# A change to a kernel

A Trainium2 kernel in Tile for eight cores. Each change is traced through the code before it is run; then its result is given, and at the end why.

## The inputs

From the reference program:

~~~python
D_MODEL = 1024
BATCH = 1
SEQ = 512
DEPTH = 1
HEAD_DIM = 64
NSA_HEADS = D_MODEL // 2 // HEAD_DIM
NSA_KV_GROUPS = 2
CMP_BLOCK = 32
CMP_STRIDE = 16
CMP_HIDDEN = 256
SEL_BLOCK = 64
SEL_TOPN = 16
NSA_WINDOW = 512
SWA_HEADS = D_MODEL // 2 // HEAD_DIM
SWA_KV_HEADS = 2
SWA_WINDOW = 128
REL_BUCKETS = 32
REL_MAX_DIST = 128
MEM_LEN = 256
XATTN_HEADS = 4
XATTN_HEAD_DIM = D_MODEL // XATTN_HEADS
D_FF = ((8 * D_MODEL // 3 + 127) // 128) * 128
NSA_WIDTH = NSA_HEADS * HEAD_DIM
NSA_KV_WIDTH = NSA_KV_GROUPS * HEAD_DIM
SWA_WIDTH = SWA_HEADS * HEAD_DIM
SWA_KV_WIDTH = SWA_KV_HEADS * HEAD_DIM
IN_WIDTH = NSA_WIDTH + 6 * NSA_KV_WIDTH + 3 * NSA_HEADS + SWA_WIDTH + 2 * SWA_KV_WIDTH + 2 * D_MODEL
Q_BLOCK = 128
EPS = 1e-6
NEG_INF = -1e30
FORCE = 1e4
kernel_name = 'hybrid_nsa_swa_sink_macaron_layer'
~~~

The reference program's inputs, by name, type and shape, before any split over the cores:

~~~text
x: bfloat16 [1, 512, 1024]
mem: bfloat16 [1, 256, 1024]
norm_ffn1: bfloat16 [1, 1024]
w1_gate: bfloat16 [1, 1024, 2816]
w1_up: bfloat16 [1, 1024, 2816]
w1_down: bfloat16 [1, 2816, 1024]
norm_mix: bfloat16 [1, 1024]
w_in: bfloat16 [1, 1024, 4120]
cmp_pe_k: bfloat16 [1, 32, 64]
cmp_w1_k: bfloat16 [1, 2048, 256]
cmp_w2_k: bfloat16 [1, 256, 64]
cmp_pe_v: bfloat16 [1, 32, 64]
cmp_w1_v: bfloat16 [1, 2048, 256]
cmp_w2_v: bfloat16 [1, 256, 64]
attn_sinks: bfloat16 [1, 8]
rel_bias: bfloat16 [32, 16]
w_up_a: bfloat16 [1, 512, 1024]
w_up_b: bfloat16 [1, 512, 1024]
w_out: bfloat16 [1, 1024, 1024]
norm_xattn: bfloat16 [1, 1024]
norm_mem: bfloat16 [1, 1024]
w_xq: bfloat16 [1, 1024, 1024]
w_xkv: bfloat16 [1, 1024, 2048]
w_xo: bfloat16 [1, 1024, 1024]
norm_ffn2: bfloat16 [1, 1024]
w2_gate: bfloat16 [1, 1024, 2816]
w2_up: bfloat16 [1, 1024, 2816]
w2_down: bfloat16 [1, 2816, 1024]
norm_final: bfloat16 [1024]
~~~

## The kernel

This version passes the check below. Parts that the changes do not touch are left out, as marked.

~~~python
import math
from contextlib import ExitStack
import numpy as np
import ml_dtypes
import concourse.bass as bass
from concourse import mybir
BF = mybir.dt.bfloat16
F32 = mybir.dt.float32
H = mybir.dt.float16
ACT = mybir.ActivationFunctionType
ALU = mybir.AluOpType
AX = mybir.AxisListType
GROUPS = [list(range(8))]
ALL = ("core_a", "core_b", "hbm")
D = 1024
# ... lines 16 to 32 left out
def _bucket(d):
    d = np.maximum(d, 0)
    dm = np.maximum(d, 1).astype(np.float32)
    large = 16 + (np.log(dm / np.float32(16)) / np.float32(math.log(8.0)) * 16).astype(np.int32)
    large = np.minimum(large, 31)
    return np.where(d < 16, d, large)
def _tables():
# ... lines 40 to 49 left out
    sel = np.zeros((128, 3, 2, 4), np.float32)
    for h in range(4):
        sel[rows // 32 == h, :, :, h] = 1.0
    cv = np.zeros((8, 128, 2), np.float32)
    for c in range(8):
        for half in range(2):
            tok = 8 * (half * 32 + rows % 32) + c
            cv[c, :, half] = tok >= 31
    rep = np.zeros((128, 2, 128), np.float32)
    for half in range(2):
        rep[half * 32 + rows % 32, half, rows] = 1.0
    cst = np.concatenate([np.eye(128), np.kron(np.eye(4), np.eye(32)[::-1]), rep.reshape(128, 256), sel.reshape(128, 24)], axis=1)
    return one.reshape(8, 33, 2 * TABW).astype(bf), cst.astype(bf), cv.astype(bf)
def kernel(tc, ins, outs, dbg=None):
    nc = tc.nc
    V, A, PE, G, SP = nc.vector, nc.scalar, nc.tensor, nc.gpsimd, nc.sync
# ... lines 66 to 72 left out
    with ExitStack() as es:
        es.enter_context(tc.manual_schedule())
        sb = es.enter_context(tc.sbuf_pool(name="sb", bufs=1))
        wk = es.enter_context(tc.sbuf_pool(name="wk", bufs=2))
        dr = es.enter_context(tc.tile_pool(name="dr", bufs=1, space=bass.MemoryType.DRAM))
        pp = es.enter_context(tc.psum_pool(name="pp", bufs=6))
        pt = es.enter_context(tc.psum_pool(name="pt", bufs=2))
        def S(name, shape, dt=BF, tag=None, bufs=1):
            return sb.tile(shape, dt, name=name, tag=tag or name, bufs=bufs)
        def PS(shape, dt=F32):
            return pp.tile(shape, dt, name="ps", tag="ps")
        def PT(shape, dt=BF):
            return pt.tile(shape, dt, name="pst", tag="pst")
        def preload(f):
            A.preload_act_table(f)
# ... lines 88 to 94 left out
        A.dma_start(out=rows1[:], in_=ins["norm_ffn1"][0].rearrange("(k p) -> k p", p=128))
        A.dma_start(out=cst[:, 0:128], in_=cst_d[:, 0:128])
        ident, idrev, rep, sel = cst[:, 0:128], cst[:, 128:256], cst[0:64, 256:512], cst[:, 512:536]
# ... lines 98 to 113 left out
        preload(ACT.Sqrt)
# ... lines 115 to 130 left out
        xo_own = S("xown", [32, 2, D])
# ... lines 132 to 134 left out
        cval = S("cval", [128, 2])
        SP.dma_start(out=cval[:], in_=cv_d[bass.ds(pid, 1), :, :].squeeze(0))
# ... lines 137 to 140 left out
        wAB = S("wAB", [128, 8, 1280], tag="r1")
        wC = S("wC", [128, 8, 792])
        wkv = S("wkv", [128, 8, 2, 128])
        SP.dma_start(out=wAB[:, :, 512:1280], in_=win[:, :, 512:1280])
        SP.dma_start(out=wC[:, :, 536:792], in_=win[:, :, 1816:2072])
# ... lines 146 to 157 left out
        idh = S("idh", [128, 128], H)
# ... lines 159 to 162 left out
        sinkf = S("sinkf", [128, 2], F32)
        nsink = S("nsink", [128, 2], F32)
        kcS = S("kcS", [128, 2, 2, 64], H)
        def warm(n):
            ps = PT([128, 512], F32)
            for _ in range(n):
# ... lines 169 to 172 left out
        for _ in range(8):
# ... lines 174 to 176 left out
        def sumsq(tiles, ss, t0):
            for t, xx in enumerate(tiles):
                junk = S(f"jk{nf[0]}{t0}{t}", [128, D], tag=f"jk{t % 2}")
                if t % 2 == 0:
                    A.activation(junk[:], xx, ACT.Square, accum_out=ss[:, t0 + t:t0 + t + 1])
                else:
                    V.scalar_tensor_tensor(junk[:], xx, 1.0, xx, ALU.mult, ALU.mult, accum_out=ss[:, t0 + t:t0 + t + 1])
        def rdiag(ss, n, nt):
            rt = S(f"rt{n}", [128, nt], F32)
            A.activation(rt[:], ss[:], ACT.Sqrt, bias=epst[:], scale=1.0 / D)
            rr = S(f"rr{n}", [128, nt], F32)
            V.reciprocal(rr[:], rt[:])
            dg = [wk.tile([128, 128], H, name=f"dg{t}", tag=f"dg{t}", bufs=1) for t in range(nt)]
            for t in range(nt):
                V.tensor_scalar(dg[t][:], ident, rr[:, t:t + 1], None, ALU.mult)
# ... lines 192 to 199 left out
        def xpose(a):
            for t in range(2):
                pv, pa = PS([128, NV, 128], BF), PS([128, 8 - NV, 128], BF)
# ... lines 203 to 205 left out
                V.tensor_tensor(hv[:, 0:NV], pv[:].rearrange("p k (q r) -> p k q r", r=4),
                                g1F[:, 0:NV].unsqueeze(2).unsqueeze(3).to_broadcast([128, NV, 32, 4]), ALU.mult)
                for ft in range(NV, 8):
                    A.activation(hv[:, ft], pa[:, ft - NV, :].rearrange("p (q r) -> p q r", r=4), ACT.Copy, scale=g1F[:, ft:ft + 1])
        sizes = [128, 128, 96]
        act = [None, None]
        def gate_up(wg, wu, mov, ms, hooks=()):
            pg = {m: PS([128, 2, 256]) for m in ms}
            for k in range(8):
                if k >= 2 and k - 2 < len(hooks):
                    hooks[k - 2]()
                for m in ms:
                    for j, wt in enumerate((wg, wu)):
                        PE.matmul(pg[m][:sizes[m], j, :], wt[:, k, 128 * m:128 * m + sizes[m]], mov(k),
                                  start=(k == 0 and j == 0), stop=(k == 7), skip_group_check=True)
            return pg
        def silu(a, pg, ms, rb=None):
            zts, sgs = {}, {}
            for m in ms:
                z = sizes[m]
                sgs[m] = wk.tile([128, 256], H, name="sg", tag="sg", bufs=3)
                gate = pg[m][:z, 0, :]
                if rb is not None:
                    zts[m] = wk.tile([128, 2, 256], H, name="zt", tag="zt", bufs=3)
                    V.tensor_tensor(zts[m][:z], pg[m][:z], rb[:z].unsqueeze(1).to_broadcast([z, 2, 256]), ALU.mult)
                    gate = zts[m][:z, 0, :]
                A.activation(sgs[m][:z], gate, ACT.Silu)
            for m in ms:
                z = sizes[m]
                up = pg[m][:z, 1, :] if rb is None else zts[m][:z, 1, :]
                V.scalar_tensor_tensor(act[a][:z, m, :], up, 0.5 / FS, sgs[m][:z], ALU.mult, ALU.mult)
        def down_mm(a, wd, fts):
            pss = [PS([128, 2, 256]) for _ in range(len(fts) // 2)]
            for ks in ((0, 1), (2,)):
                for n, ft in enumerate(fts):
                    for kk in ks:
                        PE.matmul(pss[n // 2][:, n % 2, :], wd[:sizes[kk], kk, 128 * ft:128 * ft + 128], act[a][:sizes[kk], kk, :],
                                  start=(kk == 0 and n % 2 == 0), stop=(kk == 2), skip_group_check=True)
            return pss
        def down_out(part, pss, fts):
            for n, ps in enumerate(pss):
                dst = part[:, :, fts[2 * n]:fts[2 * n] + 2, :].rearrange("p s f i -> p f s i")
                src = ps[:].rearrange("p f (s i) -> p f s i", s=8)
                if n % 2 == 0:
                    A.copy(dst, src)
                else:
                    V.tensor_copy(dst, src)
        def a2a(cc, recv, part, n):
            return cc.remote_dma_broadcast_einops(recv, part[:].rearrange("p s f i -> p s (f i)"),
                                                  remote_sem=cc.sems[n], rearrange="R p S f -> S p R f")
        def new_act(i):
            for a in range(2):
                act[a] = S(f"act{i}{a}", [128, 3, 256], H, tag=f"act{a}")
            return [S(f"part{i}_{a}", [128, 8, 8, 32], H, tag=f"part{a}") for a in range(2)]
        class norm:
            def __init__(self, n, xs, Wd):
                self.Wd = Wd
                gc = gcol(n)
                sq = wk.tile([128, 8, Wd], BF, name="sq", tag="sq", bufs=1)
                self.xg = wk.tile([128, 8, Wd], F32, name="xg", tag="xg", bufs=1)
                self.sq = sq
                for p in range(2):
                    A.activation(sq[:, 4 * p:4 * p + 4, :], xs[p], ACT.Square)
                for p in (1, 0):
                    sl = slice(4 * p, 4 * p + 4)
                    V.tensor_tensor(self.xg[:, sl, :], xs[p], gc[:, sl].unsqueeze(2).to_broadcast([128, 4, Wd]), ALU.mult)
            def mm(self):
                self.ps = PS([128, self.Wd])
                for k in range(8):
                    PE.matmul(self.ps[:], ones[:], self.sq[:, k, :], start=(k == 0), stop=(k == 7))
            def post(self, nxt, dsts):
                rt = wk.tile([128, self.Wd], F32, name="frt", tag="frt")
                A.activation(rt[:], self.ps[:], ACT.Sqrt, bias=epst[:], scale=1.0 / D)
                if nxt is not None:
                    preload(nxt)
                rr = wk.tile([128, self.Wd], F32, name="frr", tag="frr")
                V.reciprocal(rr[:], rt[:])
                for dst, fs, ts in dsts:
                    nf_, nt_ = fs.stop - fs.start, ts.stop - ts.start
                    V.tensor_tensor(dst, self.xg[:, fs, ts], rr[:, ts].unsqueeze(1).to_broadcast([128, nf_, nt_]), ALU.mult)
        def halves(t):
            return [t[:, 0:4, :], t[:, 4:8, :]]
        def rsum(recv, first=None):
            out = []
            for p in range(2):
                ps = PS([128, 4, 32])
                if first is not None:
                    for f4 in range(4):
                        ft = 4 * p + f4
                        PE.matmul(ps[:, f4, :], first[:, 128 * ft:128 * ft + 128], ident[0:32, 0:32],
                                  start=(f4 == 0), stop=False, skip_group_check=True)
                out.append(ps)
            for p in range(2):
                for r in range(8):
                    PE.matmul(out[p][:].rearrange("p f i -> p (f i)"), id32[:], recv[:, r, 128 * p:128 * p + 128],
                              start=(first is None and r == 0), stop=(r == 7), skip_group_check=True)
# ... lines 302 to 309 left out
        def mid_consts():
            gps = PT([128, 44])
            PE.transpose(gps[:], rows[:], ident[0:44, 0:44])
            V.tensor_copy(idh[:], ident)
            V.tensor_scalar(id32[:], ident, FS, None, ALU.mult)
            V.tensor_copy(gT[:], gps[:])
            V.tensor_copy(gF[:], gps[:, 0:40])
            V.tensor_copy(kcS[:, :, :, 62], gT[:, 40:44].rearrange("p (j m) -> p j m", j=2))
            V.memset(kcS[:, :, :, 63], 0.0)
            V.tensor_copy(sinkf[:], sink_bf[:])
            V.tensor_copy(relp[:].rearrange("p (w h g) -> p w h g", w=2, h=4), relaug[:].rearrange("p (w g h) -> p w h g", w=2, g=2))
            V.tensor_scalar(nsink[:], sinkf[:], -1.0, None, ALU.mult)
# ... lines 322 to 335 left out
        rrb = S("rrb", [128, 2, 256], F32, tag="kmg")
        def stats(a):
            sumsq([xa[a][:, t, :] for t in range(2)], ss0, 2 * a)
        def stats0():
            stats(1)
            dgs.extend(rdiag(ss0, 0, 4))
            preload(ACT.Silu)
        def spread0():
            psr = PT([128, 4, 128], F32)
            for t in range(4):
                PE.matmul(psr[:, t, :], onesh[:], dgs[t][:], start=True, stop=True, skip_group_check=True)
# ... lines 347 to 357 left out
        ka = S("ka", [128, 2, 8, 160], H)
        va = S("va", [128, 4, 384], H)
        h2 = S("h2", [128, 2, 8, 32], H, tag="hh", bufs=2)
        x1 = S("x1", [128, 8, 64], F32, tag="xr", bufs=2)
        kmg = S("kmg", [128, 8, 128], H)
        cols = [(wAB, 512), (wAB, 640), (wAB, 768), (wAB, 1024), (wC, 536)]
        big = S("big", [128, 7168], H, tag="w2")
        hB = big[:, 0:4096].rearrange("p (a r f) -> p a r f", a=2, r=8)
        cB = big[:, 4096:6144].rearrange("p (r f) -> p r f", r=8)
        gall = big[:, 6144:7168].rearrange("p (r f) -> p r f", r=8)
        if True:
            es_c = ExitStack()
            cc = es_c.enter_context(tc.collective(replica_groups=GROUPS, shared_outs=[rvt[:], ka[:], va[:], big[:]], sems=10))
            inc = [None] * 10
# ... lines 372 to 374 left out
            inc[0] = a2a(cc, rvt[:, 0], part[0], 0)
            cc.wait_inc(cc.sems[0], inc[0], acquire=[rvt[:, 0]])
            fence(rvt[0:1, 0, 7, 0:8])
            for j in range(2):
                SP.dma_start(out=wkv[:, :, j, :],
# ... lines 380 to 385 left out
            bias_load()
            SP.dma_start(out=wC[:, 0:4, 0:536], in_=win[:, 0:4, 1280:1816])
            preload(ACT.Sqrt)
            def kvproj(a):
                psk = PS([128, 5, 32])
                for j, (wt, c0) in enumerate(cols):
                    for k in range(8):
                        PE.matmul(psk[:, j, :], wt[:, k, c0:c0 + 128], h2[:, a, k, :], start=(k == 0), stop=(k == 7))
                kown = wk.tile([128, 160], H, name="kown", tag="kown")
                V.tensor_copy(kown[:], psk[:].rearrange("p j i -> p (j i)"))
                inc[2 + 2 * a] = cc.remote_dma_broadcast_einops(ka[:, a], kown[:], remote_sem=cc.sems[2 + 2 * a], repeat="R p f -> S p R f")
                psv = PS([32, 384])
                for j, (wt, c0) in enumerate([(wAB, 896), (wAB, 1152), (wC, 664)]):
                    for k in range(8):
                        PE.matmul(psv[:, 128 * j:128 * j + 128], h2[:, a, k, :], wt[:, k, c0:c0 + 128], start=(k == 0), stop=(k == 7))
                vown = wk.tile([32, 384], H, name="vown", tag="vown")
                A.copy(vown[:], psv[:])
                inc[3 + 2 * a] = cc.remote_dma_broadcast_einops(va[:, 2 * a:2 * a + 2, :], vown[:], remote_sem=cc.sems[3 + 2 * a],
                                                                repeat="R (a i) c -> S (i R) a c", sizes={"i": 16, "a": 2})
            def h2dst(a):
                return [(h2[:, a, 4 * p:4 * p + 4, :], slice(4 * p, 4 * p + 4), slice(0, 32)) for p in range(2)]
            ps1 = rsum(rvt[:, 0], xo_own[:, 0, :])
            n0 = norm(1, [ps1[0][:], ps1[1][:]], 32)
            for p in range(2):
                V.tensor_copy(x1[:, 4 * p:4 * p + 4, 0:32], ps1[p][:])
            pss = down_mm(1, w1d, (0, 1, 2, 3))
            down_out(part[1], pss, (0, 1, 2, 3))
            n0.mm()
            n0.post(None, h2dst(0))
            pss = down_mm(1, w1d, (4, 5, 6, 7))
            down_out(part[1], pss, (4, 5, 6, 7))
            inc[1] = a2a(cc, rvt[:, 1], part[1], 1)
            cc.wait_inc(cc.sems[1], inc[1], acquire=[rvt[:, 1]])
            kvproj(0)
            dg3 = rdiag(ss3, 3, 2)
            memT = S("memT", [128, 8, 256], H)
            for ft in range(8):
                ps = PS([128, 256])
                for t in range(2):
                    PE.matmul(ps[:, 128 * t:128 * t + 128], memt[t][:, 128 * ft:128 * ft + 128], dg3[t][:], start=True, stop=True)
                if ft % 2:
                    A.activation(memT[:, ft, :], ps[:], ACT.Copy, scale=gcol(3)[:, ft:ft + 1])
                else:
                    V.tensor_scalar(memT[:, ft, :], ps[:], gcol(3)[:, ft:ft + 1], None, ALU.mult)
            fence(rvt[0:1, 1, 7, 0:8])
            SP.dma_start(out=wC[:, 4:8, 0:536], in_=win[:, 4:8, 1280:1816])
            for hh in range(2):
# ... lines 433 to 459 stand in the diff
            psq = PS([128, 4, 64])
            for m in range(4):
                for g in range(2):
                    for k in range(8):
# ... lines 464 to 477 stand in the diff
            SP.dma_start(out=cw1[:, j], in_=W[f"cmp_w1_{k}"].rearrange("(m p) n -> p m n", p=128))
            SP.dma_start(out=cw2[:, j], in_=W[f"cmp_w2_{k}"].rearrange("(m p) n -> p m n", p=128))
        fence(ka[0:1, 1, 7, 0:8])
        wGs = S("wGs", [128, 8, 2, 128])
        for j in range(2):
            SP.dma_start(out=wGs[:, :, j, :],
                         in_=W["w_in"][:, 2072 + D * j:2072 + D * j + D].rearrange("(k p) (c n) -> c p k n", p=128, c=8)[bass.ds(pid, 1)].squeeze(0))
        late = []
        def pace(dst, src, probe):
            SP.dma_start(out=dst, in_=src)
            late.append(probe)
            if len(late) >= 2:
                fence(late[-2])
        wup = S("wup", [128, 2, 4, D], tag="r1")
        for j, k in ((1, "w_up_b"), (0, "w_up_a")):
            for hh in range(2):
                pace(wup[:, j, 2 * hh:2 * hh + 2], fmaj(k)[:, 2 * hh:2 * hh + 2], wup[0:1, j, 2 * hh:2 * hh + 1, 0:8])
        wout = S("wout", [128, 8, D], tag="w1")
        wxq = S("wxq", [128, 8, D])
        wxo = S("wxo", [128, 8, D])
        for wt, k in ((wout, "w_out"), (wxq, "w_xq"), (wxo, "w_xo")):
            for hh in range(2):
                pace(wt[:, 4 * hh:4 * hh + 4, :], fmaj(k)[:, 4 * hh:4 * hh + 4, :], wt[0:1, 4 * hh:4 * hh + 1, 0:8])
        w2g, w2u, w2d = ffn_w(2, "w2")
        for hh in range(2):
            gu_load(2, w2g, w2u, hh)
        down_load(2, w2d)
        def lin(wt, kk, src, order=None):
            out = [PS([128, 4, 64]) for _ in range(2)]
            for k0 in range(0, kk, 4):
                for m in range(8):
                    for k in range(k0, k0 + 4):
                        PE.matmul(out[m // 4][:, m % 4, :], wt[:, k, 128 * m:128 * m + 128], src[:, k, :],
                                  start=(k == 0 and m % 4 == 0), stop=(k == kk - 1), skip_group_check=True)
            return out
        oTa = S("oTa", [128, 4, 64], H)
        oTb = S("oTb", [128, 4, 64], H)
        kcT = S("kcT", [128, 31], H)
        vc = S("vc", [31, 2, 64], H)
        NMT = S("nmt", [128, 4, 4], F32)
        DEN = S("dent", [128, 4, 4], F32)
        SCT = S("sct", [128, 4, 4], F32)
        def kview(g, j, k0, k1):
            for h in range(2):
                i0, i1 = max(k0 // 8, 32 * h) - 32 * h, min(k1 // 8, 32 * h + 32) - 32 * h
                if i0 < i1:
                    yield 256 * h + 8 * i0 - k0, 8 * (i1 - i0), ka[64 * g:64 * g + 64, h, :, 32 * j + i0:32 * j + i1].rearrange("p r i -> p i r")
        def stage1(u):
            br, half, g = u
            hg = 2 * half + g
            q, kj, k0 = (qb, 4, KB0[half]) if br == 3 else (qa, 1 + br, 0)
            n = NK[half] - k0
            ps = PS([128, 512])
            PE.matmul(ps[:, :n], idrev, bias[br == 3][g][:, 512 - n:512], start=True, stop=False, skip_group_check=True)
            for o, w, kv in kview(g, kj, k0, NK[half]):
                PE.matmul(ps[:, o:o + w], q[64 * g:64 * g + 64, half].rearrange("p m i -> p (m i)"), kv, start=False, stop=True,
                          skip_group_check=True)
            nm = NMT[:, hg, br:br + 1]
            V.tensor_reduce(nm, ps[:, :n], AX.X, ALU.max, negate=True)
            if br == 3:
                V.tensor_tensor(nm, nm, nsink[:, g:g + 1], ALU.min)
            P = wk.tile([128, 512], H, name="P", tag="P", bufs=3)
            A.activation(P[:, :n], ps[:, :n], ACT.Exp, bias=nm, accum_out=DEN[:, hg, br:br + 1])
            return P, n
        def stage2(u, P, n):
            nb = (n + 127) // 128
            w = min(n, 128)
            tp = PT([128, 4, 128], H)
            for b in range(nb):
                PE.transpose(tp[:w, b, :], P[:, 128 * b:128 * b + w], idh[:])
            pT = wk.tile([128, 4, 128], H, name="pT", tag="pT", bufs=3)
            if u[0] == 3:
                A.copy(pT[:w, :nb, :], tp[:w, :nb, :])
            else:
                V.tensor_copy(pT[:w, :nb, :], tp[:w, :nb, :])
            return pT, nb
        def stage3(u, pT, nb, oo):
            br, half, g = u
            for b in range(nb):
                if br == 0:
                    n = 15 if half == 0 else 31
                    PE.matmul(oo, pT[:n, b, :], vc[:n, g, :], start=True, stop=True, skip_group_check=True)
                else:
                    kb, c0 = {1: (0, 0), 2: (0, 128), 3: (KB0[half] // 128, 256)}[br]
                    PE.matmul(oo, pT[:, b, :], va[:, kb + b, c0 + 64 * g:c0 + 64 * g + 64], start=(b == 0), stop=(b == nb - 1),
                              skip_group_check=True)
        def finish(o16, half, g, oT):
# ... lines 565 to 666 stand in the diff
                PE.matmul(psc[64 * g:64 * g + 64, :], cw2[:, 0, ht, :], hid[:, ht, g, :], start=(ht == 0), stop=(ht == 1))
        V.tensor_scalar(kcT[:], psc[:], 0.5, None, ALU.mult)
        psw = PS([31, 2, 64])
        for g in range(2):
# ... lines 671 to 688 stand in the diff
            b0 = 512 - NK[half] + 31
            for g in range(2):
                PE.matmul(psC[g][:, half, :n], idrev, bias[0][g][:, b0:b0 + 16 * (n - 1) + 1:16], start=True, stop=False, skip_group_check=True)
                PE.matmul(psC[g][:, half, :n], qa[64 * g:64 * g + 64, half].rearrange("p m i -> p (m i)"), kcT[64 * g:64 * g + 64, :n],
                          start=False, stop=True, skip_group_check=True)
        PC = wk.tile([128, 4, 32], H, name="PC", tag="PC", bufs=1)
        for half in range(2):
            n = 15 if half == 0 else 31
            for g in range(2):
# ... lines 698 to 704 stand in the diff
            n = 15 if half == 0 else 31
# ... lines 706 to 740 stand in the diff
            sl = slice(4 * p, 4 * p + 4)
            V.scalar_tensor_tensor(mg[0][:, sl, :], gall[:, sl, 0:64], 1.0, psa[p][:], ALU.add, ALU.mult)
            V.tensor_tensor(mrg[:, sl, :], mg[0][:, sl, :], mg[1][:, sl, :], ALU.add)
        ps = lin(wout, 8, mrg)
        x2 = S("x2", [128, 8, 64], F32, tag="xr", bufs=2)
        for p in range(2):
            sl = slice(4 * p, 4 * p + 4)
            V.scalar_tensor_tensor(x2[:, sl, :], ps[p][:], 0.5, x1[:, sl, :], ALU.mult, ALU.add)
        def normed(n, xx, nxt, dsts):
            nn = norm(n, halves(xx), 64)
            warm(3)
            nn.mm()
            warm(4)
            nn.post(nxt, dsts)
        h3 = S("h3", [128, 8, 64], H, tag="hh", bufs=2)
        normed(2, x2, ACT.Exp, [(h3[:, 4 * p:4 * p + 4, :], slice(4 * p, 4 * p + 4), slice(0, 64)) for p in range(2)])
        ps = lin(wxq, 8, h3)
        qx = S("qx", [128, 8, 64], H, tag="mg0")
        V.tensor_scalar(qx[:, 0:4, :], ps[0][:], 1.0 / 16, None, ALU.mult)
        A.activation(qx[:, 4:8, :], ps[1][:], ACT.Copy, scale=1.0 / 16)
        pss = PS([128, 2, 256])
        for hd in range(4):
            for k in range(2):
                PE.matmul(pss[64 * (hd % 2):64 * (hd % 2) + 64, hd // 2, :], qx[:, 2 * hd + k, :], mkv[:, 2 * hd + k, 0:256],
                          start=(k == 0), stop=(k == 1))
        xm = S("xm", [128, 2], F32)
        xden = S("xden", [128, 2], F32)
        xr = S("xrcp", [128, 2], F32)
        px = S("px", [128, 2, 256], H, tag="mg1")
        tp = PT([128, 2, 2, 128], H)
        for j in range(2):
            V.tensor_reduce(xm[:, j:j + 1], pss[:, j, :], AX.X, ALU.max, negate=True)
            A.activation(px[:, j, :], pss[:, j, :], ACT.Exp, bias=xm[:, j:j + 1], accum_out=xden[:, j:j + 1])
        preload(ACT.Sqrt)
        for j in range(2):
            V.reciprocal(xr[:, j:j + 1], xden[:, j:j + 1])
            V.tensor_scalar(px[:, j, :], px[:, j, :], xr[:, j:j + 1], None, ALU.mult)
            for t in range(2):
                PE.transpose(tp[:, j, t, :], px[:, j, 128 * t:128 * t + 128], idh[:])
        pxT = S("pxT", [128, 2, 2, 128], H, tag="mrg")
        V.tensor_copy(pxT[:, 0], tp[:, 0])
        A.copy(pxT[:, 1], tp[:, 1])
        pso = PS([128, 8, 64])
        for hd in range(4):
            for dt in range(2):
                for t in range(2):
                    PE.matmul(pso[:, 2 * hd + dt, :], mkv[:, 2 * hd + dt, 256 + 128 * t:256 + 128 * t + 128],
                              pxT[:, hd // 2, t, 64 * (hd % 2):64 * (hd % 2) + 64], start=(t == 0), stop=(t == 1))
        ox = S("ox", [128, 8, 64], H, tag="kvo")
        V.tensor_copy(ox[:, 0:4, :], pso[:, 0:4, :])
        A.copy(ox[:, 4:8, :], pso[:, 4:8, :])
        ps = lin(wxo, 8, ox)
        x3 = S("x3", [128, 8, 64], F32, tag="xr", bufs=2)
        for p in range(2):
            sl = slice(4 * p, 4 * p + 4)
            V.tensor_tensor(x3[:, sl, :], ps[p][:], x2[:, sl, :], ALU.add)
        h4 = S("h4", [128, 2, 8, 32], H, tag="hh", bufs=2)
        normed(4, x3, ACT.Silu, [(h4[:, a], slice(0, 8), slice(32 * a, 32 * a + 32)) for a in range(2)])
        hA = S("hA", [128, 2, 8, 256], H, tag="rv")
        with tc.collective(replica_groups=GROUPS, shared_outs=[hA[:]], sems=2) as cc:
            incs = [cc.remote_dma_broadcast_einops(hA[:, p], h4[:, p].rearrange("p f i -> p (f i)"),
                                                   remote_sem=cc.sems[p], repeat="R p f -> S p R f") for p in range(2)]
            for p in range(2):
                cc.wait_inc(cc.sems[p], incs[p], acquire=[hA[:, p]])
# ... lines 805 to 808 left out
        x4 = S("x4", [128, 8, 64], F32, tag="xr", bufs=2)
# ... lines 810 to 817 left out
        with tc.collective(replica_groups=GROUPS, shared_outs=[rv2[:], ya[0][:], ya[1][:]], sems=4) as cc:
            def tail1(a):
                ps = rsum(rv2[:, a])
                for p in range(2):
                    V.tensor_tensor(x4[:, 4 * p:4 * p + 4, 32 * a:32 * a + 32], ps[p][:], x3[:, 4 * p:4 * p + 4, 32 * a:32 * a + 32], ALU.add)
# ... lines 823 to 825 left out
            def tail3(a):
# ... lines 827 to 830 left out
                A.copy(yt[a][:, 512:1024], yps[:, 512:1024])
                iy = cc.remote_dma_broadcast_einops(ya[a][:], yt[a][:], remote_sem=cc.sems[2 + a], repeat="R p f -> S p R f")
                cc.wait_inc(cc.sems[2 + a], iy, acquire=[ya[a][:]])
            def store(a):
                for q in range(2):
                    (SP, A)[q].dma_start(out=ov[a, :, 4 * q:4 * q + 4, :], in_=ya[a][:, 4 * q:4 * q + 4, :])
# ... lines 837 to 839 left out
            ii = a2a(cc, rv2[:, 0], part[0], 0)
            cc.wait_inc(cc.sems[0], ii, acquire=[rv2[:, 0]])
# ... lines 842 to 844 left out
            preload(ACT.Sqrt)
# ... lines 846 to 852 left out
            ii = a2a(cc, rv2[:, 1], part[1], 1)
            cc.wait_inc(cc.sems[1], ii, acquire=[rv2[:, 1]])
# ... lines 855 to 862 left out
        if dbg:
            for nme, t in dict(x1=x1, ka=ka, va=va, qa=qa, oTa=oTa, oTb=oTb, x2=x2, x3=x3, x4=x4, mkv=mkv,
                               kcT=kcT, vc=vc, gates=gates, ox=ox).items():
                dbg(nme, t)
~~~

## The check

Each version is built for the chip and then run in the instruction-level simulator with its race detector on. The run must end, and the outputs must be finite and agree with the reference within bounds. A version can fail by a data race, a semaphore race, a deadlock, NaN or inf, wrong values, a read of memory that it has not written, or a refusal by the build. The simulator fills memory that was never written with NaN and refuses most reads of bytes that still belong to an earlier tile. Tile gives a tile its slot at its first write; tiles of one tag take their slots in the order in which the code first writes them, while other ready work may be reordered; a deadlock over slots is found when the kernel is built.

## Change 1, to the kernel above

~~~diff
--- before.py
+++ after.py
@@ -433,27 +433,20 @@
                 SP.dma_start(out=wAB[:, 4 * hh:4 * hh + 4, 0:512], in_=win[:, 4 * hh:4 * hh + 4, 0:512])
             ps1 = rsum(rvt[:, 1], xo_own[:, 1, :])
             n1 = norm(1, [ps1[0][:], ps1[1][:]], 32)
-            kvo = S("kvo", [128, 512], H)
-            psm = PS([128, 256])
-            for k in range(8):
-                PE.matmul(psm[:], wkv[:, k, 0, :], memT[:, k, :], start=(k == 0), stop=(k == 7))
             n1.mm()
             n1.post(ACT.Exp, h2dst(1))
             for p in range(2):
                 A.copy(x1[:, 4 * p:4 * p + 4, 32:64], ps1[p][:])
-            A.copy(kvo[:, 0:256], psm[:])
-            psm2 = PS([128, 2, 128])
-            for t in range(2):
-                for k in range(8):
-                    PE.matmul(psm2[:, t, :], memT[:, k, 128 * t:128 * t + 128], wkv[:, k, 1, :], start=(k == 0), stop=(k == 7))
-            A.copy(kvo[:, 256:512], psm2[:].rearrange("p t n -> p (t n)"))
+            for a in (0,):
+                cc.wait_inc(cc.sems[2 + 2 * a], inc[2 + 2 * a], acquire=[ka[:, a]])
+                cc.wait_inc(cc.sems[3 + 2 * a], inc[3 + 2 * a], acquire=[va[:, 2 * a:2 * a + 2, :]])
+            V.tensor_copy(kmg[:].rearrange("p r (j i) -> p r j i", j=2)[:, :, :, 0:32], ka[:, 0, :, 0:64].rearrange("p r (j i) -> p r j i", j=2))
             kvproj(1)
             for a in range(2):
                 inc[6 + a] = cc.remote_dma_broadcast_einops(hB[:, a], h2[:, a].rearrange("p f i -> p (f i)"), remote_sem=cc.sems[6 + a],
                                                             repeat="R p f -> S p R f")
-                cc.wait_inc(cc.sems[2 + 2 * a], inc[2 + 2 * a], acquire=[ka[:, a]])
-                cc.wait_inc(cc.sems[3 + 2 * a], inc[3 + 2 * a], acquire=[va[:, 2 * a:2 * a + 2, :]])
-        V.tensor_copy(kmg[:].rearrange("p r (j i) -> p r j i", j=2)[:, :, :, 0:32], ka[:, 0, :, 0:64].rearrange("p r (j i) -> p r j i", j=2))
+            cc.wait_inc(cc.sems[4], inc[4], acquire=[ka[:, 1]])
+            cc.wait_inc(cc.sems[5], inc[5], acquire=[va[:, 2:4, :]])
         qa = S("qa", [128, 2, 4, 32], H)
         qb = S("qb", [128, 2, 4, 32], H)
         def qproj(q, wt, c0):
@@ -464,14 +457,6 @@
                         PE.matmul(psq[64 * g:64 * g + 64, m, :], wt[:, k, c0 + 256 * g + 64 * m:c0 + 256 * g + 64 * m + 64], h2[:, :, k, :],
                                   start=(k == 0), stop=(k == 7))
             V.tensor_scalar(q[:], psq[:].rearrange("p m (a i) -> p a m i", a=2), 0.125, None, ALU.mult)
-        qproj(qb, wC, 24)
-        psg = PS([64, 24])
-        for a in range(2):
-            for k in range(8):
-                PE.matmul(psg[32 * a:32 * a + 32], h2[:, a, k, :], wC[:, k, 0:24], start=(k == 0), stop=(k == 7))
-        gth = S("gth", [64, 24], H)
-        A.activation(gth[:], psg[:], ACT.Tanh, scale=0.5)
-        qproj(qa, wAB, 0)
         cw1 = S("cw1", [128, 2, 2, 256], tag="memT")
         cw2 = S("cw2", [128, 2, 2, 64])
         for j, k in enumerate("kv"):
@@ -565,102 +550,107 @@
             for par in range(2):
                 PE.matmul(oT[64 * par:64 * par + 64, 2 * g:2 * g + 2, 32 * half:32 * half + 32], o16[:],
                           idh[:].rearrange("p (a b i) -> p b a i", a=2, b=2)[:, par], start=True, stop=True, skip_group_check=True)
-        ooB = PS([128, 4, 64])
-        ooA = [PS([128, 2, 3, 64]) for _ in range(2)]
+        oo = [PS([128, 8, 64]) for _ in range(2)]
         pipe = []
-        def push(u, done):
-            pipe.append([u, done, stage1(u)])
-            if len(pipe) >= 2:
-                e = pipe[-2]
-                e[2] = stage2(e[0], *e[2])
-            if len(pipe) >= 3:
-                e = pipe[-3]
-                e[1](e[0], *e[2])
+        def push(u):
+            pipe.append([u, stage1(u)])
+            n = len(pipe)
+            if n >= 3:
+                pipe[n - 3].append(stage2(pipe[n - 3][0], *pipe[n - 3][1]))
+            if n >= 4:
+                out(pipe[n - 4])
+        def out(e):
+            br, half, g = e[0]
+            stage3(e[0], *e[2], oo[half][:, 2 * br + g, :])
         def flush():
-            e = pipe[-1]
-            e[2] = stage2(e[0], *e[2])
-            for e in pipe[-2:]:
-                e[1](e[0], *e[2])
-            pipe.clear()
-        def doneB(u, pT, nb):
-            br, half, g = u
-            stage3(u, pT, nb, ooB[:, 2 * half + g, :])
-        def doneA(u, pT, nb):
-            br, half, g = u
-            stage3(u, pT, nb, ooA[half][:, g, br, :])
-        push((3, 0, 0), doneB)
-        push((3, 0, 1), doneB)
-        push((1, 0, 0), doneA)
-        push((1, 0, 1), doneA)
+            n = len(pipe)
+            for k in range(3):
+                e = pipe[n - 3 + k]
+                if len(e) < 3:
+                    e.append(stage2(e[0], *e[1]))
+                out(e)
+        def seg(half, br, g):
+            return oo[half][:, 2 * br + g, :]
+        qproj(qb, wC, 24)
+        push((3, 0, 0))
+        push((3, 0, 1))
+        qproj(qa, wAB, 0)
+        psg = PS([64, 24])
+        for a in range(2):
+            for k in range(8):
+                PE.matmul(psg[32 * a:32 * a + 32], h2[:, a, k, :], wC[:, k, 0:24], start=(k == 0), stop=(k == 7))
+        gth = S("gth", [64, 24], H)
+        A.activation(gth[:], psg[:], ACT.Tanh, scale=0.5)
+        push((1, 0, 0))
         V.tensor_copy(kmg[:].rearrange("p r (j i) -> p r j i", j=2)[:, :, :, 32:64], ka[:, 1, :, 0:64].rearrange("p r (j i) -> p r j i", j=2))
         for j in range(2):
             for g in range(2):
                 for p in range(2):
                     G.tensor_copy(kcS[64 * p:64 * p + 64, j, :, 31 * g:31 * g + 31],
                                   kmg[64 * g:64 * g + 64, bass.ds((pidg % 2) * 4 + p, 2, 2), bass.ds(pidg // 2 + 64 * j, 31, 2)])
+        push((1, 0, 1))
+        gt = PS([128, 2, 24])
+        for half in range(2):
+            PE.matmul(gt[:, half, :], rep[:, 128 * half:128 * half + 128], gth[:], start=True, stop=True)
+        push((2, 0, 0))
+        gsel = S("gsel", [128, 2, 24], F32)
+        for half in range(2):
+            V.scalar_tensor_tensor(gsel[:, half, :], gt[:, half, :], 1.0, sel, ALU.add, ALU.mult)
+        graw = S("graw", [128, 2, 6], F32)
+        V.tensor_reduce(graw[:], gsel[:].rearrange("p a (b h) -> p a b h", h=4), AX.X, ALU.add)
+        push((2, 0, 1))
+        gates = S("gates", [128, 2, 3, 2], F32)
+        V.tensor_scalar(gates[:], graw[:].rearrange("p a (b g) -> p a b g", g=2), 0.5, None, ALU.mult)
+        for half in range(2):
+            V.tensor_scalar(gates[:, half, 0, :], gates[:, half, 0, :], cval[:, half:half + 1], None, ALU.mult)
         cpart = S("cpart", [128, 4, 64], H)
         gsh = S("gsh", [128, 8, 128], H, tag="part0")
         mkv = S("mkv", [128, 8, 512], H, tag="hT")
-        if True:
-            push((2, 0, 0), doneA)
-            push((2, 0, 1), doneA)
-            push((3, 1, 0), doneB)
-            psp = PS([128, 4, 64])
-            for j in range(2):
-                for ht in range(2):
-                    for m in range(2):
-                        PE.matmul(psp[:, 2 * j + ht, :], cw1[:, j, m, 128 * ht:128 * ht + 128], kcS[:, j, m, :], start=(m == 0), stop=(m == 1))
-            V.tensor_copy(cpart[:], psp[:])
-            inc[8] = cc.remote_dma_broadcast_einops(cB, cpart[:].rearrange("p a n -> p (a n)"), remote_sem=cc.sems[8], repeat="R p f -> S p R f")
-            cc.wait_inc(cc.sems[8], inc[8], acquire=[cB])
-            for a in range(2):
-                cc.wait_inc(cc.sems[6 + a], inc[6 + a], acquire=[hB[:, a]])
-            push((3, 1, 1), doneB)
-            push((1, 1, 0), doneA)
-            push((1, 1, 1), doneA)
-            es_in = S("es_in", [128, 2, 2], F32)
-            V.tensor_tensor(es_in[:], NMT[:, :, 3].rearrange("p (a g) -> p a g", a=2), sinkf[:].unsqueeze(1).to_broadcast([128, 2, 2]), ALU.add)
-            es_o = S("es_o", [128, 4], F32)
-            A.activation(es_o[:], es_in[:].rearrange("p a g -> p (a g)"), ACT.Exp)
-            V.tensor_tensor(SCT[:, :, 3], DEN[:, :, 3], es_o[:], ALU.add)
-            V.reciprocal(SCT[:, :, 3], SCT[:, :, 3])
-            o16s = [wk.tile([128, 64], H, name="o16", tag="o16", bufs=4) for _ in range(4)]
-            for hg in range(4):
-                V.tensor_scalar(o16s[hg][:], ooB[:, hg, :], SCT[:, hg, 3:4], None, ALU.mult)
-            oTBp = PS([128, 4, 64])
-            for half in range(2):
-                for g in range(2):
-                    finish(o16s[2 * half + g], half, g, oTBp)
-            V.tensor_copy(oTb[:], oTBp[:])
-            psh = PS([128, 4, 64])
-            for r in range(8):
-                PE.matmul(psh[:].rearrange("p a n -> p (a n)"), idh[:], cB[:, r, :], start=(r == 0), stop=(r == 7))
-            pbias = S("pbias", [128, 4], F32)
-            V.tensor_copy(pbias[:], psh[:, :, 62])
-            hx = S("hx", [128, 4, 62], F32, tag="jk0")
-            V.tensor_tensor(hx[:], psh[:, :, 0:62], pbias[:].unsqueeze(2).to_broadcast([128, 4, 62]), ALU.add)
-            hu = S("hu", [128, 4, 62], F32, tag="jk1")
-            V.tensor_tensor(hu[:], hx[:], hx[:], ALU.mult)
-            V.tensor_scalar(hu[:], hu[:], 0.044715, 1.0, ALU.mult, ALU.add)
-            V.tensor_tensor(hu[:], hu[:], hx[:], ALU.mult)
-            hth = S("hth", [128, 4, 62], F32, tag="xown")
-            A.activation(hth[:], hu[:], ACT.Tanh, scale=math.sqrt(2.0 / math.pi))
-            def gate_half(j):
-                psx = PS([128, 2, 8, 32])
-                for k in range(8):
-                    PE.matmul(psx[:], wGs[:, k, j, :], hB[:, :, :, 32 * k:32 * k + 32], start=(k == 0), stop=(k == 7))
-                A.activation(gsh[:, :, 64 * j:64 * j + 64].rearrange("p r (a i) -> p a r i", a=2), psx[:], ACT.Tanh, scale=0.5)
-            gate_half(1)
+        psp = PS([128, 4, 64])
+        for j in range(2):
+            for ht in range(2):
+                for m in range(2):
+                    PE.matmul(psp[:, 2 * j + ht, :], cw1[:, j, m, 128 * ht:128 * ht + 128], kcS[:, j, m, :], start=(m == 0), stop=(m == 1))
+        V.tensor_copy(cpart[:], psp[:])
+        inc[8] = cc.remote_dma_broadcast_einops(cB, cpart[:].rearrange("p a n -> p (a n)"), remote_sem=cc.sems[8], repeat="R p f -> S p R f")
+        push((3, 1, 0))
+        push((3, 1, 1))
+        kvo = S("kvo", [128, 512], H)
+        psm = PS([128, 2, 256])
+        for k in range(8):
+            PE.matmul(psm[:, 0, :], wkv[:, k, 0, :], memT[:, k, :], start=(k == 0), stop=(k == 7))
+        push((1, 1, 0))
+        for t in range(2):
+            for k in range(8):
+                PE.matmul(psm[:, 1, 128 * t:128 * t + 128], memT[:, k, 128 * t:128 * t + 128], wkv[:, k, 1, :], start=(k == 0), stop=(k == 7))
+        A.copy(kvo[:], psm[:].rearrange("p a n -> p (a n)"))
+        cc.wait_inc(cc.sems[8], inc[8], acquire=[cB])
+        for a in range(2):
+            cc.wait_inc(cc.sems[6 + a], inc[6 + a], acquire=[hB[:, a]])
+        psh = PS([128, 4, 64])
+        for r in range(8):
+            PE.matmul(psh[:].rearrange("p a n -> p (a n)"), idh[:], cB[:, r, :], start=(r == 0), stop=(r == 7))
+        push((1, 1, 1))
+        pbias = S("pbias", [128, 4], F32)
+        V.tensor_copy(pbias[:], psh[:, :, 62])
+        hx = S("hx", [128, 4, 62], F32, tag="jk0")
+        V.tensor_tensor(hx[:], psh[:, :, 0:62], pbias[:].unsqueeze(2).to_broadcast([128, 4, 62]), ALU.add)
+        hu = S("hu", [128, 4, 62], F32, tag="jk1")
+        V.tensor_tensor(hu[:], hx[:], hx[:], ALU.mult)
+        V.tensor_scalar(hu[:], hu[:], 0.044715, 1.0, ALU.mult, ALU.add)
+        V.tensor_tensor(hu[:], hu[:], hx[:], ALU.mult)
+        hth = S("hth", [128, 4, 62], F32, tag="xown")
+        A.activation(hth[:], hu[:], ACT.Tanh, scale=math.sqrt(2.0 / math.pi))
         hid = S("hid", [128, 4, 2, 31], H)
         V.scalar_tensor_tensor(hid[:].rearrange("p a g n -> p (a g n)"), hth[:].rearrange("p a n -> p (a n)"), 1.0,
                                hx[:].rearrange("p a n -> p (a n)"), ALU.add, ALU.mult)
-        gate_half(0)
-        inc[9] = cc.remote_dma_broadcast_einops(gall, gsh[:], remote_sem=cc.sems[9], rearrange="R p S f -> S p R f")
-        cc.wait_inc(cc.sems[9], inc[9], acquire=[gall])
-        es_c.close()
-        with tc.collective(replica_groups=GROUPS, shared_outs=[mkv[:]], sems=1) as cc:
-            i2 = cc.remote_dma_broadcast_einops(mkv[:], kvo[:], remote_sem=cc.sems[0], repeat="R p f -> S p R f")
-            cc.wait_inc(cc.sems[0], i2, acquire=[mkv[:]])
+        def gate_half(j):
+            psx = PS([128, 2, 8, 32])
+            for k in range(8):
+                PE.matmul(psx[:], wGs[:, k, j, :], hB[:, :, :, 32 * k:32 * k + 32], start=(k == 0), stop=(k == 7))
+            A.activation(gsh[:, :, 64 * j:64 * j + 64].rearrange("p r (a i) -> p a r i", a=2), psx[:], ACT.Tanh, scale=0.5)
+        gate_half(1)
+        push((2, 1, 0))
         psc = PS([128, 31])
         for g in range(2):
             for ht in range(2):
@@ -671,18 +661,7 @@
             for ht in range(2):
                 PE.matmul(psw[:, g, :], hid[:, 2 + ht, g, :], cw2[:, 1, ht, :], start=(ht == 0), stop=(ht == 1))
         V.tensor_scalar(vc[:], psw[:], 0.5, None, ALU.mult)
-        gt = PS([128, 2, 24])
-        for half in range(2):
-            PE.matmul(gt[:, half, :], rep[:, 128 * half:128 * half + 128], gth[:], start=True, stop=True)
-        gsel = S("gsel", [128, 2, 24], F32)
-        for half in range(2):
-            V.scalar_tensor_tensor(gsel[:, half, :], gt[:, half, :], 1.0, sel, ALU.add, ALU.mult)
-        graw = S("graw", [128, 2, 6], F32)
-        V.tensor_reduce(graw[:], gsel[:].rearrange("p a (b h) -> p a b h", h=4), AX.X, ALU.add)
-        gates = S("gates", [128, 2, 3, 2], F32)
-        V.tensor_scalar(gates[:], graw[:].rearrange("p a (b g) -> p a b g", g=2), 0.5, None, ALU.mult)
-        for half in range(2):
-            V.tensor_scalar(gates[:, half, 0, :], gates[:, half, 0, :], cval[:, half:half + 1], None, ALU.mult)
+        push((2, 1, 1))
         psC = [PS([128, 2, 31]) for _ in range(2)]
         for half in range(2):
             n = 15 if half == 0 else 31
@@ -698,7 +677,27 @@
                 hg = 2 * half + g
                 V.tensor_reduce(NMT[:, hg, 0:1], psC[g][:, half, :n], AX.X, ALU.max, negate=True)
                 A.activation(PC[:, hg, :n], psC[g][:, half, :n], ACT.Exp, bias=NMT[:, hg, 0:1], accum_out=DEN[:, hg, 0:1])
-        push((2, 1, 0), doneA)
+        es_in = S("es_in", [128, 2, 2], F32)
+        V.tensor_tensor(es_in[:], NMT[:, :, 3].rearrange("p (a g) -> p a g", a=2), sinkf[:].unsqueeze(1).to_broadcast([128, 2, 2]), ALU.add)
+        es_o = S("es_o", [128, 4], F32)
+        A.activation(es_o[:], es_in[:].rearrange("p a g -> p (a g)"), ACT.Exp)
+        gate_half(0)
+        inc[9] = cc.remote_dma_broadcast_einops(gall, gsh[:], remote_sem=cc.sems[9], rearrange="R p S f -> S p R f")
+        cc.wait_inc(cc.sems[9], inc[9], acquire=[gall])
+        es_c.close()
+        with tc.collective(replica_groups=GROUPS, shared_outs=[mkv[:]], sems=1) as cc:
+            i2 = cc.remote_dma_broadcast_einops(mkv[:], kvo[:], remote_sem=cc.sems[0], repeat="R p f -> S p R f")
+            cc.wait_inc(cc.sems[0], i2, acquire=[mkv[:]])
+        V.tensor_tensor(SCT[:, :, 3], DEN[:, :, 3], es_o[:], ALU.add)
+        V.reciprocal(SCT[:, :, 3], SCT[:, :, 3])
+        o16s = [wk.tile([128, 64], H, name="o16", tag="o16", bufs=4) for _ in range(4)]
+        for hg in range(4):
+            V.tensor_scalar(o16s[hg][:], seg(hg // 2, 3, hg % 2), SCT[:, hg, 3:4], None, ALU.mult)
+        oTBp = PS([128, 4, 64])
+        for half in range(2):
+            for g in range(2):
+                finish(o16s[2 * half + g], half, g, oTBp)
+        V.tensor_copy(oTb[:], oTBp[:])
         tpC = PT([128, 4, 128], H)
         pTC = wk.tile([32, 4, 128], H, name="pTC", tag="pTC", bufs=1)
         for half in range(2):
@@ -706,35 +705,34 @@
             for g in range(2):
                 PE.transpose(tpC[:n, 2 * half + g, :], PC[:, 2 * half + g, :n], idh[:])
             V.tensor_copy(pTC[:n, 2 * half:2 * half + 2, :], tpC[:n, 2 * half:2 * half + 2, :])
-        push((2, 1, 1), doneA)
-        psb = lin(wup[:, 1], 4, oTb)
+        flush()
         for half in range(2):
             n = 15 if half == 0 else 31
             for g in range(2):
-                PE.matmul(ooA[half][:, g, 0, :], pTC[:n, 2 * half + g, :], vc[:n, g, :], start=True, stop=True, skip_group_check=True)
+                PE.matmul(seg(half, 0, g), pTC[:n, 2 * half + g, :], vc[:n, g, :], start=True, stop=True, skip_group_check=True)
+        psb = lin(wup[:, 1], 4, oTb)
         mg = [S(f"mg{j}", [128, 8, 64], H) for j in range(2)]
         V.reciprocal(SCT[:, :, 0:3], DEN[:, :, 0:3])
         for half in range(2):
             V.tensor_tensor(SCT[:, 2 * half:2 * half + 2, 0:3], SCT[:, 2 * half:2 * half + 2, 0:3],
                             gates[:, half].rearrange("p b g -> p g b"), ALU.mult)
-        flush()
         oTAp = PS([128, 4, 64])
         t1s = [wk.tile([128, 64], F32, name="t1", tag="t1", bufs=4) for _ in range(4)]
         t2s = [wk.tile([128, 64], F32, name="t2", tag="t2", bufs=4) for _ in range(4)]
         order = [(h, g) for h in range(2) for g in range(2)]
         for h, g in order:
-            V.tensor_scalar(t1s[2 * h + g][:], ooA[h][:, g, 0, :], SCT[:, 2 * h + g, 0:1], None, ALU.mult)
+            V.tensor_scalar(t1s[2 * h + g][:], seg(h, 1, g), SCT[:, 2 * h + g, 1:2], None, ALU.mult)
         for h, g in order:
-            V.scalar_tensor_tensor(t2s[2 * h + g][:], ooA[h][:, g, 1, :], SCT[:, 2 * h + g, 1:2], t1s[2 * h + g][:], ALU.mult, ALU.add)
+            V.scalar_tensor_tensor(t2s[2 * h + g][:], seg(h, 2, g), SCT[:, 2 * h + g, 2:3], t1s[2 * h + g][:], ALU.mult, ALU.add)
+        preload(ACT.Sqrt)
+        for h, g in order:
+            o16 = wk.tile([128, 64], H, name="o16", tag="o16", bufs=4)
+            V.scalar_tensor_tensor(o16[:], seg(h, 0, g), SCT[:, 2 * h + g, 0:1], t2s[2 * h + g][:], ALU.mult, ALU.add)
+            finish(o16, h, g, oTAp)
+        V.tensor_copy(oTa[:], oTAp[:])
         for p in range(2):
             sl = slice(4 * p, 4 * p + 4)
             V.scalar_tensor_tensor(mg[1][:, sl, :], gall[:, sl, 64:128], 1.0, psb[p][:], ALU.add, ALU.mult)
-        preload(ACT.Sqrt)
-        for h, g in order:
-            o16 = wk.tile([128, 64], H, name="o16", tag="o16", bufs=4)
-            V.scalar_tensor_tensor(o16[:], ooA[h][:, g, 2, :], SCT[:, 2 * h + g, 2:3], t2s[2 * h + g][:], ALU.mult, ALU.add)
-            finish(o16, h, g, oTAp)
-        V.tensor_copy(oTa[:], oTAp[:])
         psa = lin(wup[:, 0], 4, oTa)
         mrg = S("mrg", [128, 8, 64], H)
         for p in range(2):
~~~

### Trace

1. The diff, hunk by hunk.
 - Hunk 1: drops `kvo`, `psm`, `psm2` (reads of `memT`, `wkv`) from their early place; moves the waits on sems 2 and 3 and the first `kmg` copy before `kvproj(1)`; puts the waits on sems 4 and 5 after the `hB` sends.
 - Hunk 2: moves `qproj(qb)`, `psg`, `gth`, `qproj(qa)` below the weight loads. Context lines there: `cw1` (tag "memT") and `cw2`.
 - Hunk 3: `ooA`/`ooB` (3 PSUM tiles) become `oo` (2 tiles, [128, 8, 64] F32); a deeper pipe; gates, `psp`, `psm`, `psh`, gelu, `gate_half(1)` interleaved with pushes.
 - Hunk 4: `gt`..`gates` removed from here; `push((2, 1, 1))` moves up.
 - Hunk 5: `es_in`, `es_o`, `gate_half(0)`, the sem 9 send, the `mkv` collective, `o16s` and `oTb` follow `PC`.
 - Hunk 6: `flush()` earlier, `seg` replaces `ooA`, a new combining order, `mg[1]` after `oTa`.

2. Early waits. `cc.wait_inc(cc.sems[2 + 2 * a], inc[2 + 2 * a], ...)` with a = 0 uses inc[2] and inc[3], both set by `kvproj(0)`, which stands above. Sems 4 and 5 use inc[4], inc[5] from `kvproj(1)`, also above. Does any core wait before the peers can send? Each core issues its `kvproj(0)` sends before this wait, so the wait can be met. The `kmg` copy reads only `ka[:, 0]`, acquired two lines before. `kmg` shares its tag with `rrb`; `rrb`'s printed role is the FFN1 row scale, ahead of `rsum`, so the slot is free by then as far as printed lines show.

3. Pipe indices. On push i (from 0) the length is n = i+1; stage2 runs on entry n-3 = i-2, and `out` on entry n-4 = i-3. i=0 and 1: nothing; i=2: stage2 of 0; i=3: stage2 of 1, out of 0. There are 12 pushes. At i=11: stage2 of 9, out of 8. `flush` takes 9, 10, 11; entry 9 has length 3 and is only emitted; 10 and 11 get stage2 and then out. All 12 are emitted once. P has 3 buffers: P_i needs the slot of P_{i-3}, read by stage2 in push i-1. That holds. pT_{i-2} needs the slot of pT_{i-5}, emitted in push i-2. That holds too.

4. Bank of `oo`. [8, 64] F32 is 2048 bytes, one bank. Segment 2*br+g runs from 0 to 7, with branch 3 at 6 and 7. Does `start=(b == 0)` of one segment break another? By the Trainium skill's PSUM page a first matmul clears the written-bits of the whole bank on the quadrants it writes (here all four), but not the data; only groups still open there lose. Each `stage3` issues its blocks back to back, and TensorE matmuls complete in program order by the same page, so no group is open across another. The same reasoning covers `psm`, whose half 0 is complete before the half 1 starts.

5. Readers of `oo`. `o16s` reads seg(·, 3, ·): entries 0, 1, 6, 7, emitted at pushes 3, 4, 9, 10, all above. `es_in` reads `NMT[:, :, 3]`, written by stage1 of those same four. seg 1 and 2 are read after `flush`, seg 0 after the `pTC` matmuls. `gates` is written before the `SCT` product.

6. The moved `memT` reads. Question: do they still own their bytes? `memT = S("memT", [128, 8, 256], H)` is written before hunk 1, with `bufs=1` by default, tag "memT". Then, in context, `cw1 = S("cw1", [128, 2, 2, 256], tag="memT")` takes the same single slot. `SP.dma_start(out=cw1[:, j], ...)` is its first write, at j=0. Previously the matmuls reading `memT` (`psm`, `psm2`) stood in hunk 1's removed lines, before that DMA. Now the last reads are `PE.matmul(psm[:, 0, :], wkv[:, k, 0, :], memT[:, k, :], ...)` and the `psm[:, 1, ...]` ones, after `push((3, 1, 1))` and `push((1, 1, 0))`.

7. Following the order. `cw1` can be given the slot only when every reader of `memT` has finished, so the `cw1` DMA waits for the `psm` matmuls. On PE, `psp` comes first: `PE.matmul(psp[:, 2 * j + ht, :], cw1[:, j, m, ...], kcS[:, j, m, :], ...)`, above `push((3, 1, 0))`. Its first trip, j=0, ht=0, m=0, reads `cw1`, so it waits for the DMA. The `psm` matmuls stand behind it on the same engine. The chain is: `cw1` DMA waits for `psm`; `psm` waits behind `psp`; `psp` waits for the `cw1` DMA. That is a cycle.

8. Could reordering break it by running `psm` ahead of `psp`? Both are `PS` tiles of tag "ps", and tiles of one tag are first written in code order. The first write of `psp` is the matmul that reads `cw1`; between it and `psm` stand the `ps` tiles of pushes (3,1,0) and (3,1,1). `psm`'s first write cannot precede `psp`'s. So the cycle stands even with other work moved. The context under `tc.manual_schedule()` rules out an advance of `psm` as well: every engine issues its instructions in the order written.

9. Could the slot be a different one? `S` passes `bufs=bufs` with default 1 and neither call overrides it; `memT` takes its name as tag, and `cw1` names that tag. One slot. 4096 bytes per partition against 2048 for `cw1`: the bytes coincide whatever the size.

10. Other places briefly. PSUM at the end: `oo` (2), `psb` (2), `oTAp` (1) make 5 of 6 live "ps" tiles. At `psC`: 2 for `oo`, 2 for `psC`, and the stage1 tiles drain by Exp. `kvo` is written as [128, 512] from `psm` viewed as 512 columns, a legal ScalarE read of PSUM, and the `mkv` send comes after it. `wkv` keeps its own tag.

11. Weighing. Waits, pipe depth, written-bits and bank counts come out consistent. The moved `memT` matmuls now lie after a reader of the tile that replaces `memT` in a one-slot tag; this holds on every schedule and is a cycle over slots, met when the kernel is built, before any run could show wrong bytes. The forecast is a deadlock.

Verdict before the run: it deadlocks (chance of passing: 4 in 100).

### Result

The version deadlocked.

~~~text
concourse.bass_interp.DeadlockException: Deadlock detected!
Tile cw1_839 (needed by I-841, InstDMACopy from kernel.py::463) is waiting for a slot of tag 'memT' of pool 'sb' (bufs=1); all of that tag's slots are held by memT_671.
If the tiles on a line above must be live at the same time, raise bufs= for their tag or give some of them another tag.
Core 0, ins I-842, InstDMACopy from kernel.py::464 deadlocked waiting for instruction I-841, InstDMACopy from kernel.py::463 to start in instruction I-842
Core 0, ins I-843, InstDMACopy from kernel.py::463 deadlocked waiting for instruction I-842, InstDMACopy from kernel.py::464 to start in instruction I-843
Core 0, ins I-844, InstDMACopy from kernel.py::464 deadlocked waiting for instruction I-843, InstDMACopy from kernel.py::463 to start in instruction I-844
Core 0, ins I-845, InstDMACopy from kernel.py::150 deadlocked waiting for instruction I-844, InstDMACopy from kernel.py::464 to start in instruction I-845
Core 0, ins I-847, InstDMACopy from kernel.py::468 deadlocked waiting for instruction I-845, InstDMACopy from kernel.py::150 to start in instruction I-847
Core 0, ins I-848, InstDMACopy from kernel.py::468 deadlocked waiting for instruction I-847, InstDMACopy from kernel.py::468 to start in instruction I-848
Core 0, ins I-850, InstDMACopy from kernel.py::472 deadlocked waiting for instruction I-848, InstDMACopy from kernel.py::468 to start in instruction I-850
Core 0, ins I-851, InstDMACopy from kernel.py::472 deadlocked waiting for instruction I-850, InstDMACopy from kernel.py::472 to start in instruction I-851
Core 0, ins I-852, InstDMACopy from kernel.py::150 deadlocked waiting for instruction I-850, InstDMACopy from kernel.py::472 to complete in instruction I-852
Core 0, ins I-852, InstDMACopy from kernel.py::150 deadlocked waiting for instruction I-851, InstDMACopy from kernels/tile_ow
~~~

## Trying a fix

Steps 6 to 8 found this fault: I-841 (kernel.py::463) is the first `cw1` DMA, needing slot 'memT' (bufs=1) for cw1_839, held by memT_671. The later lines are queued DMAs; the last is cut. A repair must put both `psm` loops before `psp`, without claiming more SBUF.

~~~diff
--- before.py
+++ after.py
@@ -574,5 +574,13 @@
         qproj(qb, wC, 24)
         push((3, 0, 0))
+        kvo = S("kvo", [128, 512], H)
+        psm = PS([128, 2, 256])
+        for k in range(8):
+            PE.matmul(psm[:, 0, :], wkv[:, k, 0, :], memT[:, k, :], start=(k == 0), stop=(k == 7))
         push((3, 0, 1))
+        for t in range(2):
+            for k in range(8):
+                PE.matmul(psm[:, 1, 128 * t:128 * t + 128], memT[:, k, 128 * t:128 * t + 128], wkv[:, k, 1, :], start=(k == 0), stop=(k == 7))
+        A.copy(kvo[:], psm[:].rearrange("p a n -> p (a n)"))
         qproj(qa, wAB, 0)
         psg = PS([64, 24])
@@ -616,13 +624,5 @@
         push((3, 1, 0))
         push((3, 1, 1))
-        kvo = S("kvo", [128, 512], H)
-        psm = PS([128, 2, 256])
-        for k in range(8):
-            PE.matmul(psm[:, 0, :], wkv[:, k, 0, :], memT[:, k, :], start=(k == 0), stop=(k == 7))
         push((1, 1, 0))
-        for t in range(2):
-            for k in range(8):
-                PE.matmul(psm[:, 1, 128 * t:128 * t + 128], memT[:, k, 128 * t:128 * t + 128], wkv[:, k, 1, :], start=(k == 0), stop=(k == 7))
-        A.copy(kvo[:], psm[:].rearrange("p a n -> p (a n)"))
         cc.wait_inc(cc.sems[8], inc[8], acquire=[cB])
         for a in range(2):
~~~

Every `memT` read now precedes the first `cw1` read on TensorE, and needs none of the loads queued behind the `cw1` DMA. The slot can be released. `psm` spans one push, before `oo` is first written, so the six PSUM slots suffice; no tag is added to SBUF. The other shared tags, such as "r1" and "w2", have their old readers ahead of the new ones. The remaining risk is a fault in the reordered pipe that the deadlock hid. Chance of passing: 86 in 100.

The patched version passed the check.

The run confirms that moving the `psm` matmuls ahead of `psp` ends the deadlock, and it showed no second fault; the patched version was not run on a chip. The patch cures the fault. It gives up the place of the `psm` loops around `push((1, 1, 0))`. "must put both `psm` loops before `psp`" is too strong: giving `cw1` another slot, in a tag of enough size whose earlier tile is already done with, would also break the cycle without more SBUF. The forecast's word on "w2" rests partly on left-out lines.

## Why change 1 failed

The rule that decides the case: a tile of a one-slot tag cannot be written until the last reader of the tile that holds the slot is done, so no such reader may depend, through its engine's order, a DMA queue or its data, on an instruction that waits for the new tile's slot or data. The single slot comes from `bufs=1` in `S` and from the message. In the earlier kernel the `psm` and `psm2` matmuls stood before the `cw1` loads, which protected the shared tag.

On a chip. The build stops while the instructions are being ordered, so no program exists and nothing reaches a chip.

The trace in hindsight. Steps 6 to 8 decided it.

Step 2 is wrong to call the role of `rrb` printed: the printed lines show only its declaration, and its uses are left out.

To carry over. When a change moves the last reads of a tile later, look for another tile of the same one-slot tag loaded in between, and check whether the moved reads depend on anything that waits for that tile: an instruction ahead of them on their engine, a load queued behind that tile's load, or an operand computed from it.
